# A change to a kernel

A Trainium2 kernel in Tile. Each change is traced through the code before it is run; then its result is given, and at the end why.

## The inputs

From the reference program:

~~~python
D_MODEL = 1024
BATCH = 1
SEQ = 2048
DEPTH = 1
GRID_W = 64
CTX_LEN = 256
N_HEADS = 8
N_KV_HEADS = 2
HEAD_DIM = 64
KV_GROUP = N_HEADS // N_KV_HEADS
ATTN_WIDTH = N_HEADS * HEAD_DIM
KV_WIDTH = N_KV_HEADS * HEAD_DIM
WINDOW = 128
BLOCK = 128
ROPE_THETA = 10000.0
POOL_WINDOWS = (2, 4, 8, 16)
N_POOL_GROUPS = 4
POOL_WIDTH = D_MODEL - ATTN_WIDTH
POOL_GROUP_DIM = POOL_WIDTH // N_POOL_GROUPS
MIX_WIDTH = ATTN_WIDTH + POOL_WIDTH
IN_COLS = ATTN_WIDTH + 2 * KV_WIDTH + POOL_WIDTH
N_EXPERTS = 64
TOP_K = 8
N_EXPERT_GROUPS = 8
EXPERTS_PER_GROUP = N_EXPERTS // N_EXPERT_GROUPS
TOPK_GROUPS = 4
D_EXPERT = 256
D_SHARED = 256
ROUTED_SCALE = 2.5
EXPERT_BLOCK = 128
EPS = 1e-6
kernel_name = "hybrid_window_gqa_pool_moe_dit_layer"
F32 = jnp.float32
_drawn_inputs = setup_inputs
def setup_inputs(seed: int = 0) -> dict:
    key = jax.random.key(seed)
    ks = jax.random.split(key, 24)
    D, L = D_MODEL, DEPTH
    def nrm(k, shape, scale):
        return jax.random.normal(k, shape, F32) * scale
    return {
        "x": nrm(ks[0], (BATCH, SEQ, D), 1.0),
        "c": nrm(ks[1], (BATCH, D), 1.0),
        "ctx": nrm(ks[2], (BATCH, CTX_LEN, D), 1.0),
        "c_ctx": nrm(ks[3], (D,), 1.0),
        "w_ada": nrm(ks[4], (L, D, 6 * D), 0.5 * D ** -0.5),
        "b_ada": nrm(ks[5], (L, 6 * D), 0.02),
        "norm1_g": 1.0 + nrm(ks[6], (L, D), 0.05),
        "norm2_g": 1.0 + nrm(ks[7], (L, D), 0.05),
        "w_in": nrm(ks[8], (L, D, IN_COLS), D ** -0.5),
        "attn_sink": nrm(ks[9], (L, N_HEADS), 0.5),
        "pool_w": nrm(ks[10], (L, N_POOL_GROUPS, POOL_GROUP_DIM, POOL_GROUP_DIM), POOL_GROUP_DIM ** -0.5),
        "pool_scale": 1.0 + nrm(ks[11], (L, POOL_WIDTH), 0.1),
        "w_out": nrm(ks[12], (L, MIX_WIDTH, D), MIX_WIDTH ** -0.5),
        "w_router": nrm(ks[13], (L, D, N_EXPERTS), D ** -0.5),
        "router_bias": nrm(ks[14], (L, N_EXPERTS), 0.01),
        "w_gate": nrm(ks[15], (L, N_EXPERTS, D, D_EXPERT), D ** -0.5),
        "w_up": nrm(ks[16], (L, N_EXPERTS, D, D_EXPERT), D ** -0.5),
        "w_down": nrm(ks[17], (L, N_EXPERTS, D_EXPERT, D), D_EXPERT ** -0.5),
        "ws_gate": nrm(ks[18], (L, D, D_SHARED), D ** -0.5),
        "ws_up": nrm(ks[19], (L, D, D_SHARED), D ** -0.5),
        "ws_down": nrm(ks[20], (L, D_SHARED, D), D_SHARED ** -0.5),
        "final_g": 1.0 + nrm(ks[21], (D,), 0.05),
    }
def setup_inputs(seed=0):
    import zlib
    import numpy as np
    out = dict(_drawn_inputs(seed))
    spreads = {}
    factors = {'attn_sink': 8.0}
    for name, (base, spread) in spreads.items():
        noise = np.random.default_rng([zlib.crc32(name.encode()), seed]).standard_normal(out[name].shape)
        drawn = base * np.exp(spread * noise) if base else spread * noise
        out[name] = __import__('jax').numpy.asarray(drawn.astype(out[name].dtype))
    for name, factor in factors.items():
        out[name] = (out[name] * factor).astype(out[name].dtype)
    return out
~~~

## The kernel

This version passes the check below. Parts that the changes do not touch are left out, as marked.

~~~python
import functools
from contextlib import ExitStack
import numpy as np
import concourse.bass as bass
import concourse.tile as tile
from concourse import mybir
from concourse._compat import with_exitstack
F32 = mybir.dt.float32
F32R = mybir.dt.float32r
BF = mybir.dt.bfloat16
I32 = mybir.dt.int32
AF = mybir.ActivationFunctionType
OP = mybir.AluOpType
AX = mybir.AxisListType
PSUM = bass.MemoryType.PSUM
DRAM = bass.MemoryType.DRAM
P = 128
D = 1024
S = 2048
NT = S // P
CTX = 256
NH = 8
NKV = 2
HD = 64
QW = NH * HD
KW = NKV * HD
ZW = 1280
NE = 64
DE = 256
EPS = 1e-6
BIG = 1.0e30
WINDOWS = (2, 4, 8, 16)
SROWS = S + P
CAPS = [640, 640, 560, 512, 512, 480, 448, 432, 432, 416, 384, 384, 384, 384, 368, 368,
        352, 352, 336, 336, 336, 320, 320, 304, 304, 304, 288, 288, 288, 288] + [256] * 28 + [128] * 6
SH0 = 2
def shape_constants():
    f = np.float32
    rows = np.repeat(np.arange(S // 64), 64).astype(f)
    cols = np.tile(np.arange(64), S // 64).astype(f)
    inv = (f(10000.0) ** (-np.arange(16, dtype=f) / f(16))).astype(f)
    ar = rows[:, None] * inv[None]
    ac = cols[:, None] * inv[None]
# ... lines 44 to 57 left out
    before = np.broadcast_to((g[None, :] < g[:, None]).astype(f).reshape(1, 64), (P, 64))
# ... lines 59 to 67 left out
C_ID, C_TRI, C_EDGE = 0, 128, 256
C_EB = C_EDGE + 64
C_BEF = C_EB + NE
C_W = C_BEF + 64
C_ECOL = C_W
C_ITEM = C_ECOL + 68
C_MASK = C_ITEM + 192
def bcast(ap, n=P):
    return bass.AP(tensor=ap.tensor, offset=ap.offset, ap=[[0, n]] + [list(a) for a in ap.ap[1:]])
@with_exitstack
def layer(ctx: ExitStack, tc, a, rope, cpack, out, stop=99):
    nc = tc.nc
    V, G, A, T, SY = nc.vector, nc.gpsimd, nc.scalar, nc.tensor, nc.sync
    x = a["x"][0]
    dp = ctx.enter_context(tc.tile_pool(name="dscr", bufs=1, space=DRAM))
    MODS = dp.tile([2, 6 * D], F32, name="MODS")
    Qd = dp.tile([NT, P, NH * P], F32, name="Qd")
    Kd = dp.tile([P, 2, NKV, CTX + S], F32, name="Kd")
    Vd = dp.tile([CTX + S, NKV * P], F32, name="Vd")
    Dd = dp.tile([P, 2, 4, S], F32, name="Dd")
    WOd = dp.tile([P, 2, 8, D], F32, name="WOd")
    X2 = dp.tile([SROWS, D], F32, name="X2")
    ACC = dp.tile([SROWS, D], F32, name="ACC")
    TAB = dp.tile([NE * S, 2], F32, name="TAB")
    XT = dp.tile([NT, P, D], F32, name="XT")
    const = ctx.enter_context(tc.tile_pool(name="const", bufs=1))
    cst = const.tile([P, C_W], F32, name="cst")
    SY.dma_start(cst, cpack[:, :C_W])
    ident = cst[:, C_ID:C_ID + P]
    tri = const.tile([P, P], BF, name="tri")
    V.tensor_copy(tri, cst[:, C_TRI:C_TRI + P])
    onesb = const.tile([P, P], BF, name="onesb")
    V.memset(onesb, 1.0)
    tok = const.tile([P, NT], I32, name="tok")
    G.iota(tok, pattern=[[P, NT]], base=0, channel_multiplier=1)
    pays = const.tile([P, NT, 8, 2], F32, name="pays")
    V.tensor_copy(pays[:, :, :, 0].bitcast(I32), tok[:, :, None].to_broadcast([P, NT, 8]))
    zt = const.tile([P, 32], F32, name="zt")
    V.memset(zt, 0.0)
    dmy = const.tile([P, 1], I32, name="dmy")
    G.iota(dmy, pattern=[[0, 1]], base=S, channel_multiplier=1)
    V.tensor_copy(zt.rearrange("p (b t) -> p b t", t=2)[:, :, 0].bitcast(I32), dmy.to_broadcast([P, 16]))
    nsink = const.tile([P, NH], F32, name="nsink")
    def init_tables(pool):
        zero = pool.tile([P, D], F32, name="raw")
        G.memset(zero, 0.0)
        wait_for(SY.dma_start(X2[S:SROWS, :], zero), tail["w_in"])
        wait_for(SY.dma_start(ACC[S:SROWS, :], zero), tail["w_in"])
        SY.dma_start(nsink, bcast(a["attn_sink"]))
        V.tensor_scalar(nsink, nsink, -1.0, None, op0=OP.mult)
        wait_for(SY.dma_start(TAB.rearrange("(e p b) t -> p e (b t)", e=NE, p=P),
                              zt[:, None, :].to_broadcast([P, NE, 32])), tail["w_in"])
    def split(hi, lo, src, E=V):
        return (A.activation(hi, src, AF.Copy),
                E.tensor_tensor(lo, src, hi.bitcast(F32), op=OP.subtract))
    def mm3(ps, lh, ll, rh, rl, first=True, last=True):
        T.matmul(ps, lh, rh, start=first, stop=False)
        T.matmul(ps, lh, rl, start=False, stop=False)
        T.matmul(ps, ll, rh, start=False, stop=last)
    def rstd_of(pool, ssq, tag=""):
        n = ssq.shape[1]
        v = pool.tile([P, n], F32, name="rv" + tag)
        V.tensor_scalar(v, ssq, 1.0 / D, EPS, op0=OP.mult, op1=OP.add)
        t = pool.tile([P, n], I32, name="rt" + tag)
        V.tensor_scalar(t, v.bitcast(I32), 1, None, op0=OP.logical_shift_right)
        y = pool.tile([P, n], F32, name="ry" + tag)
        V.tensor_scalar(y.bitcast(I32), t, -1.0, float(0x5F3759DF), op0=OP.mult, op1=OP.add)
        h = pool.tile([P, n], F32, name="rh" + tag)
        V.tensor_scalar(h, v, -0.5, None, op0=OP.mult)
        w = pool.tile([P, n], F32, name="rw" + tag)
        for _ in range(3):
            if n == 1:
                V.scalar_tensor_tensor(w, y, h, y, op0=OP.mult, op1=OP.mult)
            else:
                V.tensor_tensor(w, y, h, op=OP.mult)
                V.tensor_tensor(w, w, y, op=OP.mult)
            V.scalar_tensor_tensor(y, w, 1.5, y, op0=OP.add, op1=OP.mult)
        return y
    tail = {}
    def queue_after(later, earlier):
        tc.add_manual_dep(later.ins, earlier.ins.name, mybir.DependencyInfo(
            mybir.DependencyClass.NoSync, mybir.DependencyReason.DATA), reason="order of issue")
    def wait_for(later, earlier):
        tc.add_manual_dep(later.ins, earlier.ins.name, mybir.DependencyInfo(
            mybir.DependencyClass.Sync, mybir.DependencyReason.DATA), reason="room on the queues")
    def norm_mod(pool, small, xt, am, bm, name, E=G, store=None, bufs=1):
        h = pool.tile([P, D], F32, name=name, bufs=bufs)
        ssq = small.tile([P, 1], F32, name="ssq")
        tail["square"] = A.activation(h, xt, AF.Square, accum_out=ssq)
        if store is not None:
            store[0].dma_start(store[1], xt)
        r = rstd_of(small, ssq)
        V.scalar_tensor_tensor(h, xt, r, am, op0=OP.mult, op1=OP.mult)
        E.tensor_tensor(h, h, bm, op=OP.add)
        return h
    with ExitStack() as ph:
        wp = ph.enter_context(tc.tile_pool(name="p_w", bufs=1))
        hp = ph.enter_context(tc.tile_pool(name="p_h", bufs=1))
        qp = ph.enter_context(tc.tile_pool(name="p_pool", bufs=1))
        sp = ph.enter_context(tc.tile_pool(name="p_s", bufs=1))
        small = ph.enter_context(tc.tile_pool(name="p_small", bufs=2))
        pq = ph.enter_context(tc.tile_pool(name="p_q", bufs=2, space=PSUM))
        pt = ph.enter_context(tc.tile_pool(name="p_t", bufs=3, space=PSUM))
        pm = ph.enter_context(tc.tile_pool(name="p_m", bufs=1, space=PSUM))
        cs = sp.tile([P, 2, 8], F32, name="cs")
        craw = sp.tile([P, 2, 8], F32, name="craw")
        SY.dma_start(craw[:, 0, :], a["c"].rearrange("o (p j) -> p (o j)", j=8))
        SY.dma_start(craw[:, 1, :], a["c_ctx"].rearrange("(p j) -> p j", j=8))
        A.activation(cs, craw, AF.Exp, scale=-1.0)
        V.tensor_scalar(cs, cs, 1.0, None, op0=OP.add)
        V.reciprocal(cs, cs)
        V.tensor_tensor(cs, cs, craw, op=OP.mult)
        wada = a["w_ada"][0].rearrange("(p j) n -> p j n", j=8)
        wih = wp.tile([P, 8, ZW], F32R, name="wih")
        wil = wp.tile([P, 8, ZW], F32R, name="wil")
        am = hp.tile([P, D], F32, name="am")
        bm = hp.tile([P, D], F32, name="bm")
        def load_x(src):
            xt = hp.tile([P, D], F32, name="xt", bufs=2)
            SY.dma_start(xt, src)
            return xt
        def token_tile(xt, am_, bm_, E=G):
            h = norm_mod(hp, small, xt, am_, bm_, "h", E)
            hh, hl = [], []
            for u in range(2):
                ps = pt.tile([P, 4, P], F32, name="tr")
                for k in range(4):
                    T.transpose(ps[:, k, :], h[:, (4 * u + k) * P:(4 * u + k + 1) * P], ident)
                hi = hp.tile([P, 4, P], F32R, name="hh", bufs=4)
                lo = sp.tile([P, 4, P], F32R, name="hl", bufs=4)
# ... lines 198 to 201 left out
        def store_kv(ps_k, ps_v, t0, rp):
            kr = sp.tile([P, NKV, 2, HD], F32, name="kr")
            vo = sp.tile([P, NKV, 2, HD], F32R, name="vo", bufs=2)
# ... lines 205 to 212 left out
            ps = pt.tile([P, 4, P], F32, name="tr")
            for v in range(NKV):
                T.transpose(ps[:, v, :], kr[:, v].rearrange("p a b -> p (a b)"), ident)
            ko = sp.tile([P, 2, NKV, P], F32R, name="ko", bufs=2)
            split(ko[:, 0], ko[:, 1], ps[:, :NKV, :])
            SY.dma_start(Kd[:, :, :, t0:t0 + P], ko.bitcast(F32))
        with tc.tile_pool(name="p_early", bufs=1, side="right") as ep:
            amc = ep.tile([P, D], F32, name="amc")
            bmc = ep.tile([P, D], F32, name="bmc")
            ng = bmc
            cs4 = sp.tile([P, 4, 8], F32R, name="cs4")
            split(cs4[:, 0:2], cs4[:, 2:4], cs)
            both = sp.tile([4, 2], F32, name="both")
            V.tensor_tensor(both, ident[0:4, 0:2], ident[0:4, 2:4], op=OP.add)
            bas = {}
            for m in (1, 0):
                bas[m] = sp.tile([P, NH * P], F32, name="qo", bufs=2)[0:4]
                V.memset(bas[m], 0.0)
            for m, n in enumerate((2, 3, 0, 1)):
                sl = slice(n * 512, (n + 1) * 512)
                c0 = 0 if m % 2 else 640
                ps = pq.tile([P, 1024], F32, name="qkv")
                for j0 in range(0, 8, 2):
                    wa = ep.tile([P, 2, 512], F32, name="wa", bufs=6)
# ... lines 237 to 247 left out
                mr = hp.tile([P, 512], F32, name="hh", bufs=4)[0:4]
                V.tensor_tensor(mr, ps[:4, :512], bas[n // 2][:, (n % 2) * 512:(n % 2) * 512 + 512], op=OP.add)
                half = slice((n % 2) * 512, (n % 2) * 512 + 512)
                for r in range(2):
                    pb = pt.tile([P, 512], F32, name="tr")
# ... lines 253 to 259 left out
            for c0, c1 in ((512, ZW), (0, 512)):
                for k in range(8):
                    wr = ep.tile([P, 2, 512], F32, name="wa", bufs=6).rearrange("p a b -> p (a b)")[:, :c1 - c0]
                    tail["w_in"] = SY.dma_start(wr, a["w_in"][0, k * P:(k + 1) * P, c0:c1])
                    split(wih[:, k, c0:c1], wil[:, k, c0:c1], wr, G if k % 3 == 1 else V)
            for i in range(2):
                hh, hl = tok_c
                ps = pq.tile([P, 1024], F32, name="qkv")
# ... lines 268 to 273 left out
        with tc.tile_pool(name="p_late", bufs=1, reuse_waits="tile", side="right") as lp:
            pT = {}
            g1 = lp.tile([P, D], F32, name="g1")
            pwT = lp.tile([P, 4, P], F32, name="pwT")
            onesf = lp.tile([P, P], F32, name="onesf")
            V.memset(onesf, 1.0)
            def mods_late(n):
                sl = slice(n * 512, (n + 1) * 512)
                acc = lp.tile([P, 512], F32, name="macc")
                for j0 in range(0, 8, 2):
                    wa = lp.tile([P, 2, 512], F32, name="wa", bufs=2)
# ... lines 285 to 291 left out
                ps = pm.tile([P, 512], F32, name="pp")
                T.matmul(ps, onesf, acc, start=True, stop=True)
                ba = lp.tile([P, 512], F32, name="bab")
# ... lines 295 to 297 left out
                else:
# ... lines 299 to 301 left out
                    if n in (8, 9):
                        n2 = lp.tile([P, 512], F32, name="macc")[0:1]
# ... lines 304 to 306 left out
            def wout_prep(k):
                raw = lp.tile([P, D], F32, name="raw")
# ... lines 309 to 311 left out
                else:
                    for n in range(2):
                        ps = pm.tile([P, 512], F32, name="pp")
# ... lines 315 to 317 left out
                hi = lp.tile([P, D], F32R, name="whi")
                lo = lp.tile([P, D], F32R, name="wlo")
# ... lines 320 to 322 left out
            def fold_prep():
                pw = lp.tile([P, 4, P], F32, name="raw")
                SY.dma_start(pw, a["pool_w"][0].rearrange("g c d -> c g d"))
                psc = lp.tile([P, 4], F32, name="psc")
                SY.dma_start(psc, a["pool_scale"][0].rearrange("(g c) -> c g", g=4))
                tw = pt.tile([P, 4, P], F32, name="tr")
                for g in range(4):
                    T.transpose(tw[:, g, :], pw[:, g, :], ident)
                V.tensor_tensor(pwT, tw, psc[:, :, None].to_broadcast([P, 4, P]), op=OP.mult)
            def chunk(ch):
                if ch < 7:
                    return max(256 * ch - 8, 0), 256 * ch + 248, pT[ch][:, :, :272], 8 if ch else 16
                if ch == 7:
                    return 1784, 1912, pT[7][:, :, :144], 8
                return 1912, S, pT[7][:, :, 128:], 8
            def pool_sums(ch):
                E = V if ch == 8 else G
                lo, hi, src, o = chunk(ch)
                ln = src.shape[2]
                pw[ch] = qp.tile([P, 4, 280], F32, name="pw", bufs=1)
                for g in range(4):
                    cur = src[:, g, :]
                    for lev in range(g + 1):
                        sh = 1 << lev
                        nx = pw[ch][:, g, :] if lev == g else qp.tile([P, 288], F32, name="ps%d" % (lev % 2))
# ... lines 348 to 357 left out
            def pool_diff(ch):
# ... lines 359 to 361 left out
                for h in range(2):
                    do = qp.tile([P, 2, 2, 264], F32R, name="do", bufs=2)
                    d = qp.tile([P, 2, 264], F32, name="dd")
# ... lines 365 to 377 left out
            for i in range(NT):
                rp = sp.tile([P, 2, 2, 2, 16], F32, name="rp", bufs=2)
                SY.dma_start(rp, rope[i * P:(i + 1) * P, :])
                hh, hl = nxt
                ps = pq.tile([P, 1024], F32, name="qkv")
# ... lines 383 to 385 left out
                pp = pm.tile([P, 512], F32, name="pp")
# ... lines 387 to 391 left out
                t1 = sp.tile([P, 10, 64], F32, name="t1")
                t2 = sp.tile([P, 10, 64], F32, name="t2")
# ... lines 394 to 400 left out
                qr = sp.tile([P, QW], F32, name="qr")
# ... lines 402 to 405 left out
                tq = pt.tile([P, 4, P], F32, name="tr")
                for k in range(4):
                    T.transpose(tq[:, k, :], qr[:, k * P:(k + 1) * P], ident)
                qo = sp.tile([P, NH, P], F32R, name="qo", bufs=2)
# ... lines 410 to 416 left out
                pr = sp.tile([P, 512], F32, name="pr")
                A.activation(pr, pp, AF.Copy)
                tp = pt.tile([P, 4, P], F32, name="tr")
# ... lines 420 to 422 left out
                if u == 0:
                    pT[ch] = qp.tile([P, 4, 280 if ch == 7 else 272], F32, name="pT", bufs=2)
# ... lines 425 to 447 left out
    def route(i, h2, idt, hT, wr, rb, small, pst, psm, tag):
        for u in range(2):
            tp = pst.tile([P, 4, P], h2.dtype, name="tr")
# ... lines 451 to 454 left out
        pl = psm.tile([P, 512], F32, name=tag)
        for k in range(8):
            T.matmul(pl[:, :NE], hT[:, k, :], wr[:, k, :], start=(k == 0), stop=(k == 7))
        sc = small.tile([P, NE], F32, name="sc")
        A.activation(sc, pl[:, :NE], AF.Exp, scale=-1.0)
        V.tensor_scalar(sc, sc, 1.0, None, op0=OP.add)
        V.reciprocal(sc, sc)
        bi = small.tile([P, NE], F32, name="bi")
        V.tensor_tensor(bi, sc, rb, op=OP.add)
        gm = small.tile([P, 8, 8], F32, name="gm")
        for g in range(8):
            V.max(gm[:, g, :], bi[:, 8 * g:8 * g + 8])
        gs = small.tile([P, 8], F32, name="gs")
# ... lines 468 to 470 left out
        eq = small.tile([P, 8, 8], F32, name="eq")
        V.tensor_tensor(eq, gj, gi, op=OP.is_equal)
        V.tensor_tensor(eq, eq, cst[:, C_BEF:C_BEF + 64].rearrange("p (a b) -> p a b", a=8), op=OP.mult)
        V.tensor_tensor(gm, gj, gi, op=OP.is_gt)
        V.tensor_tensor(gm, gm, eq, op=OP.add)
        rk = small.tile([P, 8], F32, name="rk")
        V.tensor_reduce(rk, gm, op=OP.add, axis=AX.X)
# ... lines 478 to 480 left out
        t8 = small.tile([P, 8], F32, name="t8")
        V.max(t8, bi)
        rp = small.tile([P, NE], F32, name="rpl")
        V.match_replace(out=rp, in_to_replace=t8, in_values=bi, imm_value=-2 * BIG)
        sel = small.tile([P, NE], BF, name="sel")
        V.tensor_tensor(sel, rp, bi, op=OP.not_equal)
        gt = small.tile([P, NE], F32, name="gt")
        sm = small.tile([P, 1], F32, name="sm")
        V.scalar_tensor_tensor(gt, sc, 1.0, sel, op0=OP.mult, op1=OP.mult, accum_out=sm)
        V.reciprocal(sm, sm)
        V.tensor_scalar(gt, gt, sm, 2.5, op0=OP.mult, op1=OP.mult)
        return sel, gt
    def dispatch(i, sel, gt, cum, small, psm, tag):
        pp = psm.tile([P, 512], F32, name=tag)
# ... lines 495 to 497 left out
        ncum = small.tile([P, NE], BF, name="cum", bufs=2)
# ... lines 499 to 502 left out
        pi = small.tile([P, NE], I32, name="pi")
        V.tensor_copy(pi, pp[:, :NE])
        plo = small.tile([P, NE], I32, name="plo", bufs=1)
        V.tensor_scalar(plo, pi, 127, 4, op0=OP.bitwise_and, op1=OP.logical_shift_left)
        V.tensor_scalar(pi, pi, 7, None, op0=OP.logical_shift_right)
        ad = small.tile([P, NE], F32, name="ad")
        V.tensor_tensor(ad, pi, plo, op=OP.add)
        V.tensor_tensor(ad, ad, cst[:, C_EB:C_EB + NE], op=OP.add)
        V.tensor_tensor(ad, ad, sel, op=OP.mult)
        s8 = small.tile([P, 8], F32, name="s8")
        V.max(s8, ad)
        si = small.tile([P, 8], I32, name="si")
        V.tensor_scalar(si, s8, -1.0, None, op0=OP.add)
        pay = pays[:, i]
        jk = small.tile([P, NE], F32, name="jk", bufs=1)
        for k in range(8):
            V.scalar_tensor_tensor(jk, ad, s8[:, k:k + 1], gt, op0=OP.is_equal, op1=OP.mult,
                                   accum_out=pay[:, k, 1:2])
        for k in range(8):
            st = G.indirect_dma_start(out=TAB, in_=pay[:, k, :], in_offset=None,
                                      out_offset=bass.IndirectOffsetOnAxis(ap=si[:, k:k + 1], axis=0))
            tc.declare_no_dep(st.ins, group="tab", reason="every entry has a slot of its own")
            tc.add_to_no_dep_group("tab", st.ins)
        return ncum
    with ExitStack() as ph:
        ep = ph.enter_context(tc.tile_pool(name="a_e", bufs=1, reuse_waits="tile", side="right"))
        vp_ = ph.enter_context(tc.tile_pool(name="a_vw", bufs=1, reuse_waits="tile", side="right"))
        es_ = ph.enter_context(tc.tile_pool(name="a_es", bufs=1, reuse_waits="tile", side="right"))
        ev = ph.enter_context(tc.tile_pool(name="a_ev", bufs=1, reuse_waits="tile", side="right"))
        np_ = ph.enter_context(tc.tile_pool(name="a_nm", bufs=2, reuse_waits="tile"))
        tp_ = ph.enter_context(tc.tile_pool(name="a_th", bufs=1, reuse_waits="tile"))
        wps = [ph.enter_context(tc.tile_pool(name="a_w%d" % n, bufs=1, reuse_waits="tile")) for n in range(2)]
        vp = ph.enter_context(tc.tile_pool(name="a_v", bufs=1, reuse_waits="tile"))
        lp = ph.enter_context(tc.tile_pool(name="a_l", bufs=1, reuse_waits="tile"))
        small = ph.enter_context(tc.tile_pool(name="a_small", bufs=2, reuse_waits="tile"))
        pss = ph.enter_context(tc.tile_pool(name="a_ss", bufs=2, space=PSUM, reuse_waits="tile"))
        pst = ph.enter_context(tc.tile_pool(name="a_t", bufs=2, space=PSUM, reuse_waits="tile"))
        psm = ph.enter_context(tc.tile_pool(name="a_m", bufs=2, space=PSUM, reuse_waits="tile"))
        mask = ep.tile([P, 9 * P], F32, name="mask")
        SY.dma_start(mask, cpack[:, C_MASK:C_MASK + 9 * P])
        kc = ep.tile([P, 2, NKV, CTX], F32R, name="kc")
        G.dma_start(kc, Kd[:, :, :, :CTX])
        am = ev.tile([P, D], F32, name="am2")
        SY.dma_start(am, bcast(MODS[0:1, 4 * D:5 * D]))
        bm = ev.tile([P, D], F32, name="bm2")
        SY.dma_start(bm, bcast(MODS[0:1, 3 * D:4 * D]))
        wo = [[wps[n].tile([P, 8, 512], F32R, name="wo%s" % m) for m in "hl"] for n in range(2)]
        wr = tp_.tile([P, 8, NE], F32, name="wrt")
        rb = tp_.tile([P, NE], F32, name="rb")
        cum = None
        def span(i):
            return max(i - 1, 0), min(i + 2, NT)
        def load_qk(i):
            l0, l1 = span(i)
            nl = (l1 - l0) * P
            qs = ep.tile([P, NH, P], F32R, name="qs", bufs=2)
            G.dma_start(qs, Qd[i].rearrange("p (h t) -> p h t", h=NH))
            kw = ep.tile([P, 2, NKV, 3 * P], F32R, name="kw", bufs=2)
            G.dma_start(kw[:, :, :, :nl], Kd[:, :, :, CTX + l0 * P:CTX + l1 * P])
            live[i] = {"qk": (qs, kw, nl)}
        def load_v(i):
            l0, l1 = span(i)
            vw = vp_.tile([P, 3, NKV, P], F32R, name="vw", bufs=2)
            G.dma_start(vw[:, :l1 - l0],
                        Vd[CTX + l0 * P:CTX + l1 * P].rearrange("(b p) (v d) -> p b v d", p=P, v=NKV))
            live[i]["v"] = vw
        def load_dx(i):
            dw = vp.tile([P, 2, 4, P], F32R, name="dw", bufs=2)
            G.dma_start(dw, Dd[:, :, :, i * P:(i + 1) * P])
            xt = lp.tile([P, D], F32, name="xt", bufs=2)
            SY.dma_start(xt, x[i * P:(i + 1) * P, :])
            live[i]["dx"] = (dw, xt)
        live = {}
        load_qk(0)
        vc = vp_.tile([P, 2, NKV, P], F32R, name="vc")
# ... lines 578 to 580 left out
        def scores(i, kv):
# ... lines 582 to 585 left out
            nm = np_.tile([P, 4], F32, name="nm")
            den = np_.tile([P, 4], F32, name="den")
            pr = []
            for j in range(4):
                h = 4 * kv + j
                ss = pss.tile([P, 1024], F32, name="ss")
# ... lines 592 to 595 left out
                pj = es_.tile([P, 5 * P], F32, name="pj", bufs=11)
# ... lines 597 to 602 left out
            es = np_.tile([P, 4], F32, name="es")
# ... lines 604 to 610 left out
        def values(i, kv):
            vw, nl = live[i]["v"], live[i]["qk"][2]
            if kv == 0:
                live[i]["at"] = (vp.tile([P, 4, P], F32R, name="ath", bufs=2),
                                 vp.tile([P, 4, P], F32R, name="atl", bufs=2))
# ... lines 616 to 618 left out
            pv = psm.tile([P, 4, P], F32, name="mm")
            for b in range(nkb):
                tp = pst.tile([P, 4, P], F32, name="tr")
                for j in range(4):
                    T.transpose(tp[:, j, :], pr[j][:, b * P:(b + 1) * P], ident)
                th = tp_.tile([P, 4, P], F32R, name="th", bufs=5)
                tl = tp_.tile([P, 4, P], F32R, name="tl", bufs=5)
# ... lines 626 to 629 left out
            lo = tp_.tile([64, 4, P], F32, name="pvl", bufs=2)
            A.activation(lo, pv[64:128], AF.Copy)
            af = tp_.tile([P, 2, P], F32, name="af", bufs=2)
# ... lines 633 to 635 left out
        def project(i, n):
# ... lines 637 to 639 left out
            po = psm.tile([P, 512], F32, name="mm")
# ... lines 641 to 644 left out
            tail["add"] = V.tensor_tensor(xt[:, sl], po, xt[:, sl], op=OP.add)
# ... lines 646 to 651 left out
        def routed(i):
            hT = tp_.tile([P, 8, P], F32, name="hT")
            h2 = live.pop(i)["h2"]
            return route(i, h2, ident, hT, wr, rb, small, pst, psm, "mm")
        scores(0, 0)
        for u in (1, 0):
            for n in range(2):
                for m in range(2):
                    wo_in = G.dma_start(wo[n][m][:, 4 * u:4 * u + 4],
                                        WOd[:, m, 4 * u:4 * u + 4, n * 512:n * 512 + 512])
                    wait_for(wo_in, tail["q"])
        SY.dma_start(wr, a["w_router"][0].rearrange("(k p) e -> p k e", p=P))
        SY.dma_start(rb, bcast(a["router_bias"]))
# ... lines 665 to 688 left out
        cumc = const.tile([P, NE], BF, name="cumc")
# ... lines 690 to 693 left out
    with ExitStack() as ph:
        rawp = ExitStack()
        rp_ = rawp.enter_context(tc.tile_pool(name="m_raw", bufs=1, reuse_waits="tile", side="right"))
        wp = ph.enter_context(tc.tile_pool(name="m_w", bufs=1, reuse_waits="tile"))
        xp = ph.enter_context(tc.tile_pool(name="m_x", bufs=1, reuse_waits="tile"))
        wp2 = ph.enter_context(tc.tile_pool(name="m_w2", bufs=1, reuse_waits="tile"))
        yp = ph.enter_context(tc.tile_pool(name="m_y", bufs=1, reuse_waits="tile"))
        gp = ph.enter_context(tc.tile_pool(name="m_g", bufs=1, reuse_waits="tile"))
        small = ph.enter_context(tc.tile_pool(name="m_small", bufs=3, reuse_waits="tile"))
        psg = ph.enter_context(tc.tile_pool(name="m_pg", bufs=3, space=PSUM, reuse_waits="tile"))
        pst = ph.enter_context(tc.tile_pool(name="m_pt", bufs=2, space=PSUM, reuse_waits="tile"))
        psy = ph.enter_context(tc.tile_pool(name="m_py", bufs=3, space=PSUM, reuse_waits="tile"))
        last = []
        g2 = small.tile([P, D], F32, name="g2", bufs=1)
        identr = small.tile([P, P], F32R, name="identr", bufs=1)
        V.tensor_copy(identr, ident)
        def raw_weights(g_src, u_src, d_src):
            raws = []
            for src in (g_src, u_src):
                r = rp_.tile([P, 8, DE], F32, name="raw", bufs=3)
                SY.dma_start(r, src)
                raws.append(r)
            r = rp_.tile([P, 2, D], F32, name="raw", bufs=3)
            last[:] = [SY.dma_start(r, d_src)]
            raws.append(r)
            return raws
        def split_weights(raws, ins=None):
            gu = []
            for f in range(2):
                hi, lo = (lambda t: (t[:, 0], t[:, 1]))(wp.tile([P, 2, 8, 2, P], F32R, name="gu", bufs=3))
                for u in range(2):
                    two = split(hi[:, :, u], lo[:, :, u], raws[u][:, :, f * P:(f + 1) * P])
                    if ins is not None:
                        ins.append(two)
                gu.append((hi, lo))
            return gu
        def split_down(raws):
            wd = []
            for f in range(2):
                if len(raws) > 3:
                    V.tensor_tensor(raws[2][:, f], raws[2][:, f], g2, op=OP.mult)
                hi = wp2.tile([P, D], F32R, name="wdh", bufs=3)
                lo = wp2.tile([P, D], F32R, name="wdl", bufs=3)
                split(hi, lo, raws[2][:, f])
                wd.append((hi, lo))
            return wd
        def fetch(rows, load):
            xs = []
            for b in range(0, rows, P):
                r = min(P, rows - b)
                xg = gp.tile([P, D], F32R, name="xg", bufs=5)
                xs.append((xg, b, r, load(xg.bitcast(F32), b, r)))
            return xs
        lastx = []
        def transpose_x(xs):
            rows = sum(r for _, _, r, _ in xs)
            parts = []
            for name in ("xh", "xl"):
                if rows <= 256:
                    t = xp.tile([P, 8, 256], F32R, name=name, bufs=3)
                    parts.append([t[:, :4], t[:, 4:]])
                else:
                    parts.append([xp.tile([P, 4, 512], F32R, name=name, bufs=3) for _ in range(2)])
            xh, xl = parts
            def step(xg, b, r, done, u):
                tp = xg.bitcast(F32).rearrange("p (k t) -> p k t", k=8)[:, 4 * u:4 * u + 4, :]
                if not done:
                    tr = pst.tile([P, 4, P], F32R, name="tr")
                    for k in range(4):
                        T.transpose(tr[:, k, :r], xg[:r, (4 * u + k) * P:(4 * u + k + 1) * P], identr[:r, :r])
                    tp = tr.bitcast(F32)[:, :, :r]
                lastx[:] = [split(xh[u][:, :, b:b + r], xl[u][:, :, b:b + r], tp)[1]]
            return (xh, xl), [functools.partial(step, *x, u) for x in xs for u in range(2)]
        def ffn1(rows, xh, xl, gu, steps=()):
            steps = list(steps)
            each = -(-len(steps) // 4)
            def some():
                for _ in range(min(each, len(steps))):
                    steps.pop(0)()
            hh = [yp.tile([P, 512], F32R, name="fhh", bufs=4) for _ in range(2)]
            hl = [yp.tile([P, 512], F32R, name="fhl", bufs=4) for _ in range(2)]
            if rows >= 256:
                for f in range(2):
                    pg = psg.tile([P, 512], F32, name="g")
                    pu = psg.tile([P, 512], F32, name="g")
# ... lines 779 to 783 left out
                    sg = yp.tile([P, 512], F32, name="sg", bufs=2)
# ... lines 785 to 787 left out
            else:
                for b in range(0, rows, P):
                    r = min(P, rows - b)
                    pg = psg.tile([P, 2, 2, P], F32, name="g")
# ... lines 792 to 795 left out
                    sg = yp.tile([P, 512], F32, name="sg", bufs=2)
# ... lines 797 to 799 left out
                    tp = pst.tile([P, 4, P], F32, name="tr")
# ... lines 801 to 807 left out
        def ffn2(rows, hh, hl, wd, put):
            for b in range(0, rows, P):
                r = min(P, rows - b)
                y = [None]
                for n in range(2):
                    py = psy.tile([P, 512], F32, name="y")
                    for f in range(2):
                        mm3(py[:r], hh[f][:, b:b + r], hl[f][:, b:b + r], wd[f][0][:, n * 512:(n + 1) * 512],
                            wd[f][1][:, n * 512:(n + 1) * 512], f == 0, f == 1)
                    put(b, r, n, py, y)
        def units(rows):
            if rows <= 512:
                return [(0, rows)]
            w = 256 if rows <= 640 else 384
            return [(0, w), (w, rows - w)]
        TV = TAB.rearrange("(e p b) t -> e p (b t)", e=NE, p=P)
        def gather(xg, idx):
            G.indirect_dma_start(out=xg, out_offset=None, in_=X2,
                                 in_offset=bass.IndirectOffsetOnAxis(ap=idx, axis=0))
        def scatter(y, idx):
            G.indirect_dma_start(out=ACC, out_offset=bass.IndirectOffsetOnAxis(ap=idx, axis=0),
                                 in_=y, in_offset=None, compute_op=OP.add)
        def shared_raw():
            return raw_weights(a["ws_gate"][0].rearrange("(c p) f -> p c f", p=P),
                               a["ws_up"][0].rearrange("(c p) f -> p c f", p=P),
                               a["ws_down"][0].rearrange("(c p) f -> p c f", p=P)) + ["scale"]
        def shared_unit(o):
            def load(xg, b, r):
                SY.dma_start(xg, XT[(o + b) // P])
                return True
            return load
# ... lines 839 to 887 left out
        def shared_put(o):
            def put(b, r, n, py, y):
                if n == 0:
                    y[0] = yp.tile([P, D], F32, name="yo", bufs=2)
                A.activation(y[0][:, n * 512:(n + 1) * 512], py, AF.Copy)
                if n == 1:
                    scatter(y[0], tok[:, (o + b) // P:(o + b) // P + 1])
            return put
        eo_k = const.tile([1, NE], I32, name="eok")
        nov = const.tile([1, 1], I32, name="nov")
        ovt = const.tile([1, 2, 192], I32, name="ovt")
        THR = dp.tile([P, 192], F32, name="THR")
        def sort_experts(sp, cum):
            ec = sp.tile([NE, 68 + 192], F32, name="ec")
            SY.dma_start(ec, cpack[:NE, C_ECOL:C_ECOL + 260])
            item = ec[:, 68:]
            pc = psy.tile([P, 512], F32, name="y")
            T.matmul(pc[:NE, :NE], onesb[:, :NE], cum, start=True, stop=True)
            pc2 = psy.tile([P, 512], F32, name="y")
            T.matmul(pc2[:NE, 0:1], cum, onesb[:, 0:1], start=True, stop=True)
            cv = sp.tile([NE, 2], F32, name="cv")
            V.tensor_copy(cv[:, 0:1], pc2[:NE, 0:1])
            V.tensor_copy(cv[:, 1:2], ec[:, 64:65])
            eq = sp.tile([NE, NE], F32, name="meq")
            V.scalar_tensor_tensor(eq, pc[:NE, :NE], cv[:, 0:1], ec[:, :NE], op0=OP.is_equal, op1=OP.mult)
            rank = sp.tile([NE, 1], F32, name="rank")
            oh = sp.tile([NE, NE], F32, name="oh")
            V.scalar_tensor_tensor(oh, pc[:NE, :NE], cv[:, 0:1], eq, op0=OP.is_gt, op1=OP.add, accum_out=rank)
            V.tensor_scalar(oh, item[:, :NE], rank, None, op0=OP.is_equal)
            po = psy.tile([P, 512], F32, name="y")
            T.matmul(po[:1, :NE], ec[:, 64:65], oh, start=True, stop=True)
            eo = sp.tile([1, NE], I32, name="eo")
            V.tensor_copy(eo, po[:1, :NE])
            ps = psy.tile([P, 512], F32, name="y")
            T.matmul(ps[:NE, 0:2], oh, cv, start=True, stop=True)
            cj = sp.tile([NE, 2], F32, name="cj")
            V.tensor_copy(cj, ps[:NE, 0:2])
            nb = sp.tile([NE, 1], I32, name="nb")
            V.tensor_scalar(nb, cj[:, 0:1], 127.0, None, op0=OP.add)
            V.tensor_scalar(nb, nb, 7, None, op0=OP.logical_shift_right)
            nv = sp.tile([NE, 1], F32, name="nv")
            V.tensor_tensor(nv, nb, ec[:, 66:67], op=OP.subtract)
            ov = sp.tile([NE, 1], F32, name="ov")
            V.scalar_tensor_tensor(ov, cj[:, 0:1], ec[:, 65:66], nv, op0=OP.is_gt, op1=OP.mult)
            ovb = sp.tile([NE, 1], BF, name="ovb")
            V.tensor_copy(ovb, ov)
            pv = psy.tile([P, 512], F32, name="y")
            T.matmul(pv[:NE, 0:1], tri[:NE, :NE], ovb, start=True, stop=True)
            T.matmul(pv[:NE, 1:2], onesb[:NE, :NE], ovb, start=True, stop=True)
            st = sp.tile([NE, 2], F32, name="st")
            V.tensor_copy(st, pv[:NE, 0:2])
            V.tensor_copy(nov, st[0:1, 1:2])
            en = sp.tile([NE, 1], F32, name="en")
            V.tensor_tensor(en, st[:, 0:1], ov, op=OP.add)
            aw = sp.tile([NE, 192], F32, name="aw")
            V.tensor_scalar(aw, item, st[:, 0:1], None, op0=OP.is_ge)
            V.scalar_tensor_tensor(aw, item, en, aw, op0=OP.is_lt, op1=OP.mult)
            vals = sp.tile([NE, 2], F32, name="vals")
            V.tensor_tensor(vals[:, 0:1], ec[:, 66:67], st[:, 0:1], op=OP.subtract)
            V.scalar_tensor_tensor(vals[:, 1:2], vals[:, 0:1], -float(P), ec[:, 65:66], op0=OP.mult, op1=OP.add)
            pe = psy.tile([P, 512], F32, name="y")
            T.matmul(pe[:1, 0:192], cj[:, 1:2], aw, start=True, stop=True)
            V.tensor_copy(ovt[:, 0, :], pe[:1, 0:192])
            pb = psy.tile([P, 512], F32, name="y")
            T.matmul(pb[:1, 0:192], vals[:, 0:1], aw, start=True, stop=True)
            V.tensor_tensor(ovt[:, 1, :], pb[:1, 0:192], item[0:1], op=OP.add)
            thw = sp.tile([NE, P], F32, name="thw")
            V.tensor_copy(thw, vals[:, 1:2].to_broadcast([NE, P]))
            pth = psy.tile([P, 512], F32, name="y")
            T.matmul(pth[:, 0:192], thw, aw, start=True, stop=True)
            itb = sp.tile([P, 192], F32, name="itb")
# ... lines 959 to 962 left out
        rt = ExitStack()
        late = {}
        def between(part):
            if part == 0:
                rp = rt.enter_context(tc.tile_pool(name="m_route", bufs=1, reuse_waits="tile"))
                wr = yp.tile([P, 8, NE], F32, name="fhh", bufs=4)
                SY.dma_start(wr, a["w_router"][0].rearrange("(k p) e -> p k e", p=P))
                rb = rp.tile([P, NE], F32, name="rb")
# ... lines 971 to 973 left out
            if part == 2:
                with tc.tile_pool(name="m_sort", bufs=1, reuse_waits="tile") as sp:
# ... lines 976 to 979 left out
            h2 = gp.tile([P, D], F32R, name="xg", bufs=5)
            SY.dma_start(h2.bitcast(F32), X2[i * P:(i + 1) * P, :])
            hT = yp.tile([P, D], F32, name="yo", bufs=2).rearrange("p (k t) -> p k t", k=8)
            sel = route(i, h2, identr, hT, wr, rb, rp, pst, psy, "y")
            late["cum"] = dispatch(i, *sel, late["cum"], rp, psy, "y")
            if part == 1:
                cumf = const.tile([P, NE], BF, name="cumc2")
# ... lines 987 to 989 left out
        def expert_of(j):
            with tc.issue_after(last[0].ins) if last else ExitStack():
                return SY.value_load(eo_k[0:1, j:j + 1], min_val=0, max_val=NE - 1)
        tabs = {}
        def table(n):
            if n < len(order):
                nb = -(-CAPS[order[n]] // P)
                tabs[n] = small.tile([P, 5, 2], F32, name="tb", bufs=8)
                last[:] = [SY.dma_start(tabs[n][:, :nb], TV[bass.ds(expert_of(order[n]), 1)]
                                        .rearrange("o p b -> p (o b)")[:, :2 * nb])]
        def slot(n, j):
            def raw():
                if n == 0:
                    for m in range(3):
                        table(m)
                e = expert_of(j)
                r = raw_weights(wgu[0][bass.ds(e, 1)].rearrange("o (c p) f -> p (o c) f", p=P),
                                wgu[1][bass.ds(e, 1)].rearrange("o (c p) f -> p (o c) f", p=P),
                                a["w_down"][0][bass.ds(e, 1)].rearrange("o (c p) f -> p (o c) f", p=P))
                table(n + 3)
                return r
            us = []
            for o, w in units(CAPS[j]):
                def load(xg, b, r, o=o, n_=n):
                    gather(xg[:r], tabs[n_][:r, (o + b) // P, 0:1].bitcast(I32))
                def put(b, r, n, py, y, o=o, n_=n):
                    q = (o + b) // P
                    gate = tabs[n_][:r, q, 1:2]
                    if n == 0:
                        y[0] = yp.tile([P, D], F32, name="yo", bufs=2)
                    sl = slice(n * 512, (n + 1) * 512)
                    V.scalar_tensor_tensor(y[0][:r, sl], py[:r], gate, g2[:r, sl], op0=OP.mult, op1=OP.mult)
                    if n == 1:
                        scatter(y[0][:r], tabs[n_][:r, q, 0:1].bitcast(I32))
# ... lines 1024 to 1028 left out
        def overflow(sp):
            n_ov = nc.values_load(nov[0:1, 0:1], min_val=0, max_val=192)
            with tc.For_i(0, n_ov, 1) as it:
                e = SY.value_load(ovt[0:1, 0, bass.ds(it, 1)], min_val=0, max_val=NE - 1)
                q = SY.value_load(ovt[0:1, 1, bass.ds(it, 1)], min_val=0, max_val=15)
                tb = sp.tile([P, 2], F32, name="otb")
                SY.dma_start(tb, TV[bass.ds(e, 1)].rearrange("o p (b t) -> p (o b) t", t=2)[:, bass.ds(q, 1), :]
                             .rearrange("p b t -> p (b t)"))
                th = sp.tile([P, 1], F32, name="oth")
                SY.dma_start(th, THR[:, bass.ds(it, 1)])
                pid = sp.tile([P, 2], F32, name="opid")
# ... lines 1040 to 1042 left out
                rows = sp.tile([P, 2], F32, name="orow")
# ... lines 1044 to 1049 left out
                idx = sp.tile([P, 1], I32, name="oidx")
                V.tensor_copy(idx, rows[:, 0:1])
                V.tensor_tensor(rows[:, 1:2], tb[:, 1:2], pid[:, 1:2], op=OP.mult)
                xg = sp.tile([P, D], F32, name="oxg")
                gather(xg, idx[:, 0:1])
                xT = sp.tile([P, 8, P], F32, name="oxT")
                for u in range(2):
                    tp = pst.tile([P, 4, P], F32, name="tr")
# ... lines 1058 to 1060 left out
                pg = psg.tile([P, 512], F32, name="g")
                for u in range(2):
                    wg = sp.tile([P, 8, DE], F32, name="owg")
# ... lines 1064 to 1067 left out
                wd = sp.tile([P, 2, D], F32, name="owg")
                SY.dma_start(wd, a["w_down"][0][bass.ds(e, 1)].rearrange("o (c p) f -> p (o c) f", p=P))
                sg = sp.tile([P, DE], F32, name="osg")
                A.activation(sg, pg[:, :DE], AF.Silu)
                V.tensor_tensor(sg, pg[:, DE:], sg, op=OP.mult)
                tp = pst.tile([P, 4, P], F32, name="tr")
                for f in range(2):
                    T.transpose(tp[:, f, :], sg[:, f * P:(f + 1) * P], ident)
                hT_ = sp.tile([P, 2, P], F32, name="ohT")
                V.tensor_copy(hT_, tp[:, :2])
                yo = sp.tile([P, D], F32, name="oyo")
                for n in range(2):
                    py = psy.tile([P, 512], F32, name="y")
# ... lines 1081 to 1087 left out
        def final_load(t, ac=None):
            if ac is None:
                ac = fin["p"].tile([P, D], F32, name="ac", bufs=4)
            SY.dma_start(ac, ACC[t * P:(t + 1) * P, :])
            return ac
        def final_norm(t0, acs):
            n = len(acs)
            ssq = small.tile([P, 2], F32, name="ssq2", bufs=2)
            for k, ac in enumerate(acs):
                sq = fin["p"].tile([P, D], F32, name="sq")
                A.activation(sq, ac, AF.Square, accum_out=ssq[:, k:k + 1])
            r = rstd_of(small, ssq[:, :n], "2" if n == 2 else "")
            for k, ac in enumerate(acs):
                V.scalar_tensor_tensor(ac, ac, r[:, k:k + 1], fin["g"], op0=OP.mult, op1=OP.mult)
                SY.dma_start(out[0, (t0 + k) * P:(t0 + k + 1) * P, :], ac)
        def early_put(b, r, n, py, y):
            if b == 0 and n == 0:
                fin["y"] = wp.tile([P, 4, D], F32, name="gu", bufs=3)
            A.activation(fin["y"][:, b // P, n * 512:(n + 1) * 512], py, AF.Copy)
# ... lines 1107 to 1121 left out
        def at(n, total, ask=False):
# ... lines 1123 to 1125 left out
            if u == 1:
                rawp.close()
                with tc.tile_pool(name="o_s", bufs=1, side="right") as sp:
                    overflow(sp)
                fin["p"] = ph.enter_context(tc.tile_pool(name="f_s", bufs=1, reuse_waits="tile", side="right"))
                fin["g"] = fin["p"].tile([P, D], F32, name="fg")
                SY.dma_start(fin["g"], bcast(a["final_g"].rearrange("(o d) -> o d", o=1)))
                for t in range(0, 4 * SH0, 2):
                    final_norm(t, [final_load(t), final_load(t + 1)])
                    if t == 2:
                        room = [yp.tile([P, D], F32, name="yo", bufs=2) for _ in range(2)]
                        room += [wp2.tile([P, D], F32, name=t, bufs=3) for t in ("wdh", "wdl")]
# ... lines 1138 to 1146 left out
_INS = ["x", "c", "ctx", "c_ctx", "w_ada", "b_ada", "norm1_g", "norm2_g", "w_in", "attn_sink", "pool_w",
        "pool_scale", "w_out", "w_router", "router_bias", "w_gate", "w_up", "w_down", "ws_gate", "ws_up",
        "ws_down", "final_g"]
def kernel(**inputs):
# ... lines 1151 to 1156 left out
    for name, arr in named:
        arrays[f"in_{name}_dram"] = arr
        aps[name] = nc.dram_tensor(f"in_{name}_dram", arr.shape, mybir.dt.from_np(arr.dtype),
                                   kind="ExternalInput").ap()
    out = nc.dram_tensor("out_0_dram", (1, S, D), F32, kind="ExternalOutput").ap()
# ... lines 1162 to 1166 left out
~~~

## The check

Each version is built for the chip and then run in the instruction-level simulator with its race detector on. The run must end, and the outputs must be finite and agree with the reference within bounds. A version can fail by a data race, a semaphore race, a deadlock, NaN or inf, wrong values, a read of memory that it has not written, or a refusal by the build. The simulator fills memory that was never written with NaN and refuses most reads of bytes that still belong to an earlier tile. Tile gives a tile its slot at its first write; tiles of one tag take their slots in the order in which the code first writes them, while other ready work may be reordered; a deadlock over slots is found when the kernel is built. The race detector takes semaphore waits and drains, with what follows from them, as order. Queue order serves between TensorE's matmuls and transposes, except in the row-tile case below; on another engine it does not order a compute instruction's write after an earlier compute instruction's read, whatever the distance. It also counts as data races, when nothing orders them, two engines on one PSUM bank and 32-partition quadrant, reads included; two matmuls from different row tiles of one tiling mode into one bank and quadrant; and two Pool instructions in which different Q7 cores both read or both write the same 16 partitions, the cores being counted from each operand's start partition. A wait on an engine's compute instruction covers its earlier compute instructions. Most reads of SBUF or PSUM bytes last written under another tensor's name are refused, padding included.

## Change 1, to the kernel above

~~~diff
--- before.py
+++ after.py
@@ -128,20 +128,17 @@
         n = ssq.shape[1]
         v = pool.tile([P, n], F32, name="rv" + tag)
         V.tensor_scalar(v, ssq, 1.0 / D, EPS, op0=OP.mult, op1=OP.add)
-        t = pool.tile([P, n], I32, name="rt" + tag)
-        V.tensor_scalar(t, v.bitcast(I32), 1, None, op0=OP.logical_shift_right)
         y = pool.tile([P, n], F32, name="ry" + tag)
-        V.tensor_scalar(y.bitcast(I32), t, -1.0, float(0x5F3759DF), op0=OP.mult, op1=OP.add)
+        V.tensor_scalar(y, v, -0.5, None, op0=OP.pow)
         h = pool.tile([P, n], F32, name="rh" + tag)
-        V.tensor_scalar(h, v, -0.5, None, op0=OP.mult)
+        V.tensor_scalar(h, ssq, -0.5 / D, -0.5 * EPS, op0=OP.mult, op1=OP.add)
         w = pool.tile([P, n], F32, name="rw" + tag)
-        for _ in range(3):
-            if n == 1:
-                V.scalar_tensor_tensor(w, y, h, y, op0=OP.mult, op1=OP.mult)
-            else:
-                V.tensor_tensor(w, y, h, op=OP.mult)
-                V.tensor_tensor(w, w, y, op=OP.mult)
-            V.scalar_tensor_tensor(y, w, 1.5, y, op0=OP.add, op1=OP.mult)
+        if n == 1:
+            V.scalar_tensor_tensor(w, y, h, y, op0=OP.mult, op1=OP.mult)
+        else:
+            V.tensor_tensor(w, y, h, op=OP.mult)
+            V.tensor_tensor(w, w, y, op=OP.mult)
+        V.scalar_tensor_tensor(y, w, 1.5, y, op0=OP.add, op1=OP.mult)
         return y
     tail = {}
     def queue_after(later, earlier):
@@ -514,10 +511,11 @@
         si = small.tile([P, 8], I32, name="si")
         V.tensor_scalar(si, s8, -1.0, None, op0=OP.add)
         pay = pays[:, i]
-        jk = small.tile([P, NE], F32, name="jk", bufs=1)
-        for k in range(8):
-            V.scalar_tensor_tensor(jk, ad, s8[:, k:k + 1], gt, op0=OP.is_equal, op1=OP.mult,
-                                   accum_out=pay[:, k, 1:2])
+        jk = small.tile([P, 8, NE], F32, name="jk", bufs=1)
+        V.tensor_tensor(jk, ad[:, None, :].to_broadcast([P, 8, NE]), s8[:, :, None].to_broadcast([P, 8, NE]),
+                        op=OP.is_equal)
+        V.tensor_tensor(jk, jk, gt[:, None, :].to_broadcast([P, 8, NE]), op=OP.mult)
+        V.tensor_reduce(pay[:, :, 1], jk, op=OP.add, axis=AX.X)
         for k in range(8):
             st = G.indirect_dma_start(out=TAB, in_=pay[:, k, :], in_offset=None,
                                       out_offset=bass.IndirectOffsetOnAxis(ap=si[:, k:k + 1], axis=0))
~~~

### Trace

1. Hunks in order.
 - `rstd_of`: tags `rt` and `rt2` disappear. `y` comes from `pow` on `v`, and `h` is computed from `ssq` instead of `v`. The three Newton rounds become one. The tags `rv`, `ry`, `rh`, `rw` stay.
 - `dispatch`: `jk` grows from `[P, NE]` to `[P, 8, NE]` F32, bufs=1, in the pool passed as `small`. Eight `scalar_tensor_tensor` instructions with `accum_out` become two `tensor_tensor` and one `tensor_reduce` into `pay[:, :, 1]`.
 - No PSUM tile or explicit semaphore is touched.

2. Arithmetic of `rstd_of`. Here `v = ssq/1024 + 1e-6` and `h = ssq*(-0.5/1024) - 0.5e-6`, which is `-0.5*v` up to rounding. For a mean square of 1, `v = 1`, `y = 1`, `w = -0.5`, and `y = (-0.5+1.5)*1 = 1`. A seed with relative error e leaves about 1.5*e^2 after one round, so a seed near fp32 precision needs only one. `v` is at least 1e-6, hence no pow of zero. This closes numerically.

3. Legality and order in `rstd_of`. For n = 2, `ssq[:, :n]` has been written by `accum_out=ssq[:, k:k + 1]` for k = 0 and 1 before `rstd_of` reads it. For n = 1, `norm_mod` fills `ssq` through its Square. The new reader of `ssq` follows the old reader on the same engine, and Tile tracks the next slot reuse. Is the removed `rt` read elsewhere? Its only reader was the removed bit-pattern line.

4. Values in `dispatch`. `ad[:, None, :]` broadcasts over the eight slots and `s8[:, :, None]` over the 64 experts, both to `[P, 8, 64]`. At k = 0 the compare is with the largest address, at k = 4 with the fifth, and at k = 7 with the eighth. The addresses carry an expert base, and `ad` is multiplied by `sel`. `V.max(s8, ad)` copies values of the same row, so equality finds that slot. The product leaves one gate and 63 zeros, and the sum over X leaves the gate. The result has shape `[P, 8]`, as does `pay[:, :, 1]` with element step 2. The lines that form the address base are partly left out, but they are unchanged.

5. Does the reduce leave the payload half written? `pays[..., 0]` holds token ids from the start, and `pay[:, :, 1]` writes only column 1. The following `G.indirect_dma_start(... in_=pay[:, k, :] ...)` reads both columns. The reduce now writes all eight before the first scatter, and Tile sees the overlap of `pays[:, i]`. The in-place `tensor_tensor(jk, jk, ...)` uses identical element order, and `tensor_tensor` has no two-port split of one source. The reduce output is F32, so no low-precision accumulation arises.

6. Space: `jk` was 64*4 = 256 bytes and is now 8*64*4 = 2048 bytes, growth 1792. On trn2 the Trainium skill (SBUF) gives 224 KiB less 16 KiB for descriptors, about 208 KiB per partition. Small tiles are taken at 32 bytes.

7. The bottom pool `const` spans every phase: cst 448*4 = 1792, tri 256, onesb 256, tok 64, pays 1024, zt 128, dmy 32, nsink 32, cumc 128, eok 256, nov 32, ovt 1536, cumc2 128. Total: 5664.

8. MoE phase while `between` has `m_route` open, before the change:
 - m_raw: 3*8192 = 24576.
 - m_w: `gu` 2*8*2*128*4 = 16384, times 3 = 49152.
 - m_x: `xh` and `xl` 8192 each, times 3 = 49152.
 - m_w2: 2*3*4096 = 24576.
 - m_y: fhh 8192, fhl 8192, sg 4096, yo 8192 = 28672.
 - m_g: 5*4096 = 20480.
 - m_small: g2 4096, identr 512, tb 8*64 = 512, ssq2 64, five `rstd` tags at 3*32 = 480; sum 5664.
 
 With const this is 207936.

9. `m_route`, bufs=1, before: rb, sc, bi, gm, eq, rpl, gt, cum (two of 128), pi, ad, plo, jk are twelve items of 256 = 3072. gs, rk, t8, sm, s8, si add 192 and sel 128, giving 3392. The phase stands at 211328, inside about 212,800 by about 1,500. The growth of 1792 less 96 for `rt2` is 1696, so the total becomes 213024, which is about 200 bytes over. If `final_norm` is also called with one tile, as its `"2" if n == 2 else ""` provides for, the untagged set adds 384 after the change: 213408.

10. Could `m_sort` be the real peak, with `m_route` hidden under it? Its printed tiles are ec 1056, meq 256, oh 256, eo 256, aw 768, thw 512, itb 768, and ten small ones at 32 = 320: 4192. That fits with `m_route` closed (212128) and would not fit with it open (215520), so the two must be separate. `m_route` after the change is 3392+1792 = 5184, which overtakes `m_sort` by 992. The larger sort pool therefore does not cover the growth.

11. The attention phase, as an independent count:
 - a_e: mask 4608, kc 4096, qs 8192, kw 12288 = 29184.
 - a_vw 8192, a_es 11*2560 = 28160, a_ev 8192, a_nm 192.
 - a_th: wrt 2048, rb 256, th and tl 20480, pvl 4096, af 2048, hT 4096 = 33024.
 - a_w0 and a_w1: 65536. a_v: 16384. a_l: xt 8192.
 - a_small before: 2*2688 + plo 256 + jk 256 = 5888.
 
 With const this is 208608.

12. Step 11 lacks `h2`. `live.pop(i)["h2"]` needs a `[P, D]` tile, 4096 bytes from `norm_mod`; its call is in left-out lines. With one buffer under its own tag the old total is 212704, 288 below the limit. The new one adds 1792 and drops 2*32 for `rt`: 214432, 1440 above. If `h2` shares a tag, this phase fits, so this count supports the finding but does not carry it alone.

13. What would make both counts fit? `const` would have to exclude tiles first written later (1952 bytes); small tiles taking less than 32 bytes could make only step 9's count fit. `const` is entered before every phase and stays below them all, and SBUF tiles are padded, so neither is indicated. Left-out lines could add tiles but could not shrink printed ones. The margin in step 9 is thin.

14. Weighing: the arithmetic, operand shapes, dependencies and payload writes close. The one open matter is the eightfold `jk` in pools that were already within about 1.7 KiB of capacity. Two phases pass the limit on the printed sizes, in attention subject to the unseen `h2` call. The forecast is a refusal for lack of SBUF space at build, before any instruction runs; the residual chance of passing lies in the allocator's exact accounting.

Verdict before the run: the build refuses it (chance of passing: 30 in 100).

### Result

The version was refused by the build.

~~~text
ValueError: Not enough space for pool "a_small" with 7.4375 kb per partition, max_allocated=0 in MemoryType.SB. There was 5.875 kb per partition left
  Pool allocated at kernel.py:535
  line 1161, in kernel: layer(tc, aps, aps["rope"], aps["cpack"], out)
~~~

## Trying a fix

Step 12 found this fault. The message's 7.4375 KiB is its a_small, 5888+1792-64 = 7616 bytes; 5.875 KiB left is 6016, a 1600-byte shortfall. The batched jk needs 2048 bytes outside SBUF; after its last printed read, pp has exactly that in PSUM, also for step 9.

~~~diff
--- before.py
+++ after.py
@@ -512,5 +512,5 @@
         V.tensor_scalar(si, s8, -1.0, None, op0=OP.add)
         pay = pays[:, i]
-        jk = small.tile([P, 8, NE], F32, name="jk", bufs=1)
+        jk = pp.rearrange("p (k e) -> p k e", k=8)
         V.tensor_tensor(jk, ad[:, None, :].to_broadcast([P, 8, NE]), s8[:, :, None].to_broadcast([P, 8, NE]),
                         op=OP.is_equal)
~~~

Without the jk tag a_small falls to 5568 bytes against 6016, and step 9's total to 210976. Each Vector instruction takes at most one PSUM input and writes F32, and Tile orders the new writes after the reads of pp. No PSUM slot is added, but pp is held longer. A left-out late read of pp is unlikely. The remaining risk is a second fault that the refusal hid, such as the pow seed or its values. Chance of passing: 80 in 100.

The patched version was refused by the build.

~~~text
DOES NOT COMPILE: (TensorScalarPtr: I-311)Source Kernel "kernel:"File "kernel.py",line 132 [INTERNAL_ERROR] [NCC_IXCG864] ISA check failed
 6# 0x00005611F2FFF59B in bin/walrus_driver
[cut]
~~~

### A second try, on top of the first

The first fault is gone: every pool now fits, and a second fault that it hid shows. By the hunk header, line 128 of the failing version is `n = ssq.shape[1]`, so line 132 is `V.tensor_scalar(y, v, -0.5, None, op0=OP.pow)`, the change's new seed. The ISA check refuses it; the rest of the message is stack frames, then cut. The one-op form passes elsewhere, as in `nsink`, with mult, so the likely culprit is pow on the Vector engine. No other printed line uses it. With one round kept, the repair must supply a legal seed whose error e makes 1.5*e^2 fall to rounding level; the old bit seed would need all three. The Trainium skill (ScalarE: Activation LUTs) advises a Vector reciprocal and a Sqrt ACTIVATE for Rsqrt, in either order exact enough here.

~~~diff
--- before.py
+++ after.py
@@ -130,5 +130,6 @@
         V.tensor_scalar(v, ssq, 1.0 / D, EPS, op0=OP.mult, op1=OP.add)
         y = pool.tile([P, n], F32, name="ry" + tag)
-        V.tensor_scalar(y, v, -0.5, None, op0=OP.pow)
+        A.activation(y, v, AF.Sqrt)
+        V.reciprocal(y, y)
         h = pool.tile([P, n], F32, name="rh" + tag)
         V.tensor_scalar(h, ssq, -0.5 / D, -0.5 * EPS, op0=OP.mult, op1=OP.add)
~~~

Both instructions have forms used elsewhere in the kernel: an activation between F32 SBUF tiles and an in-place reciprocal. Sqrt was measured at most 58 ULP off over [1,2), and the remaining Newton round reduces such an error to rounding level. No tile is added, and Tile orders Scalar against Vector on `y`. New risks are the extra Scalar step in the schedule, another activation table set, and a further build refusal hidden behind this one. Chance of passing: 82 in 100.

The patched version passed the check.

The pass shows that one Newton round on the Sqrt seed and `jk` in `pp` work together; the first edit alone was refused, the second was never run alone, and nothing ran on a chip. The patch cures both faults. It gives up the single-instruction seed for two instructions on two engines, and holds `pp`'s slot through the reduce. No left-out line of `dispatch` follows the new `jk`.

## Why change 1 failed

The deciding rule for space comes from the first message: a pool whose summed tags exceed the remaining room is refused at build, and that room depends on every other pool then open. Before the change `a_small` fitted with 128 bytes to spare, because `jk` held one slot's row at a time.

The first refusal hid a second fault. An instruction must also pass the instruction set's check; matching shapes and dtypes are not enough. That check comes at code generation, after the pools are placed, and it refused the Vector `pow` with an immediate exponent. The message gives the line and not the field that failed, so whether `pow` is refused in every form on that engine is not shown. Replacing that one line was enough to pass. The old seed was protected because it used only a shift, a multiply and an add.

On a chip. The build refuses this version, so no program exists and nothing reaches a chip.

The trace in hindsight. The forecast of a space refusal was right. Step 12 decided it, with step 11's pool sum.

Step 12 is false in "288 below the limit" and "1440 above": the message gives 128 below and 1600 above. The printed tiles and `h2` together fall 160 bytes short of the space that the message implies if step 6's limit is taken as exactly 208 KiB. Its `h2` tile was a guess about left-out lines, which the remaining room supports.

Step 14 is false in "The one open matter is the eightfold `jk`", and so in placing the residual chance of passing in the allocator's exact accounting. Step 3 checked the operands of `rstd_of` for legality, but not whether the Vector engine takes `pow`; the second refusal was about that.

Step 9's overflow by about 200 bytes in the MoE phase was never reached in the failing version, so the ranking there stays open. The patched version has no `jk` in `m_route`, so by the same count it does not have that fault.

To carry over. When a change batches a loop by widening a scratch tile, add the growth for every pool passed to that helper and compare it with each pool's remaining room. Here 1792 bytes, less the 64 that `rt` freed, met a spare 128. When it brings in a new operation, ask also whether the issuing engine accepts it in that form.
